# A change to a kernel

A Trainium2 kernel in raw Bass. Each change is traced through the code before it is run; then its result is given, and at the end why.

## The inputs

From the reference program:

~~~python
D_MODEL = 1024
BATCH = 1
SEQ = 256
DEPTH = 2
N_EVEN = (DEPTH + 1) // 2
N_ODD = DEPTH // 2
CONV_WIDTH = 4
NORM_EPS = 1e-6
LRU_WIDTH = D_MODEL
LRU_BLOCKS = 16
LRU_BLOCK = LRU_WIDTH // LRU_BLOCKS
LRU_C = 8.0
SSD_WIDTH = D_MODEL
SSD_HEAD_DIM = 64
SSD_HEADS = SSD_WIDTH // SSD_HEAD_DIM
SSD_GROUPS = 2
SSD_STATE = 128
SSD_CHUNK = 128
SSD_CONV_CH = SSD_WIDTH + 2 * SSD_GROUPS * SSD_STATE
REC_IN = 2 * LRU_WIDTH + SSD_WIDTH + SSD_CONV_CH + SSD_HEADS
REC_OUT = LRU_WIDTH + SSD_WIDTH
ATT_HEADS = 16
ATT_HEAD_DIM = D_MODEL // ATT_HEADS
ATT_WIDTH = ATT_HEADS * ATT_HEAD_DIM
ROPE_DIM = ATT_HEAD_DIM // 4
ROPE_THETA = 500000.0
DILATED_PATTERNS = ((128, 1), (512, 4), (2048, 16))
FFN_HIDDEN = -(-8 * D_MODEL // (3 * 256)) * 256
CHUNK = 64
Q_BLOCK = 128
MLA_HEADS = 8
MLA_Q_LORA = 512
MLA_KV_LORA = 256
MLA_NOPE = 128
MLA_ROPE = 64
MLA_V = 128
MLA_WIDTH = MLA_HEADS * MLA_V
ROPE_BASE = 10000.0
RWKV_HEAD = 64
RWKV_HEADS = D_MODEL // RWKV_HEAD
GLA_HEADS = 4
def setup_inputs(seed=0):
    out = dict(first_inputs(seed))
    for name, value in second_inputs(seed + 1).items():
        if name != "x":
            out[name + "_2"] = value
    return out
def setup_inputs(seed=0):
    import zlib
    import numpy as np
    out = dict(_drawn_inputs(seed))
    spreads = {}
    factors = {'lru_b_r': 8.0,
     'lru_b_i': 8.0,
     'att_norm': 3.026,
     'att_q_norm': 5.515,
     'att_k_norm': 5.918,
     'norm_post_2': 3.047,
     'rwkv_k_a_2': 4.559,
     'rwkv_r_k_2': 4.173}
    for name, (base, spread) in spreads.items():
        noise = np.random.default_rng([zlib.crc32(name.encode()), seed]).standard_normal(out[name].shape)
        drawn = base * np.exp(spread * noise) if base else spread * noise
        out[name] = jnp.asarray(drawn.astype(out[name].dtype))
    for name, factor in factors.items():
        out[name] = (out[name] * factor).astype(out[name].dtype)
    return out
~~~

## The kernel

This version passes the check below. Parts that the changes do not touch are left out, as marked.

~~~python
from contextlib import ExitStack
import numpy as np
import concourse.bass as bass
from concourse import mybir
F32 = mybir.dt.float32
F32R = mybir.dt.float32r
I32 = mybir.dt.int32
ALU = mybir.AluOpType
ACT = mybir.ActivationFunctionType
AX = mybir.AxisListType.X
P = 128
T = 256
TT = T // P
D = 1024
DK = D // P
# ... lines 16 to 19 left out
CH = 64
CAUSAL = P + T
# ... lines 22 to 48 left out
    chunks = np.where(k // CH <= q // CH, 0.0, 1e30)
# ... lines 50 to 70 left out
    at, n = {}, 0
    for name, a in parts.items():
        at[name] = (n, n + a.shape[1])
# ... lines 74 to 85 left out
    at, pack, row = {}, 0, 0
# ... lines 87 to 89 left out
        at[name] = (pack, row, n)
# ... lines 91 to 103 left out
        self.sem, self.counts = sem, {}
    def due(self, eng, n=1):
        k = self.counts[id(eng)] = self.counts.get(id(eng), 0) + n
        return k
# ... lines 108 to 117 left out
def program(nc, A, out, stop=None):
    with ExitStack() as ctx:
        def sem(name):
            return Count(ctx.enter_context(nc.semaphore(name)))
        def flat(x):
            return x.rearrange("p a b -> p (a b)")
# ... lines 124 to 126 left out
        with nc.sbuf_tensor("arena", [P, AR - COMMON], F32) as arena:
# ... lines 128 to 131 left out
        X_SHIFT, H_SHIFT, HIDDEN_SHIFT = (16, 16), (16, 16), (48, 48)
# ... lines 133 to 136 left out
        def buf(*shape):
            n = int(np.prod(shape))
            at = place[0]
            place[0] += n
            assert place[0] <= AR, ("the arena is too small", place[0])
            v = common[:, at:at + n] if at < COMMON else arena[:, at - COMMON:at - COMMON + n]
            if len(shape) == 2:
                v = v.rearrange("p (a b) -> p a b", a=shape[0])
            if len(shape) == 3:
                v = v.rearrange("p (a b c) -> p a b c", a=shape[0], b=shape[1])
            return v
# ... lines 148 to 154 left out
        def rounded(*shape, at=None):
            n = int(np.prod(shape))
            if at is None:
                at = aligned()
                place[0] += n
            assert COMMON <= at and at + n <= AR, ("the arena is too small", at)
            views_made[0] += 1
            with ExitStack() as room:
                if at > COMMON:
                    room.enter_context(nc.sbuf_tensor(f"below_{views_made[0]}", [P, at - COMMON], F32))
                v = room.enter_context(nc.sbuf_tensor(f"rounded_{views_made[0]}", [P, n], F32R))
            return shaped(v[:, :], shape)
# ... lines 167 to 177 left out
        def const(name):
            return cst[:, CONST_AT[name][0]:CONST_AT[name][1]]
        ident, ones, ones64, half, tri = (const(n) for n in ("ident", "ones", "ones64", "half", "tri"))
        cols = buf(PACKS * P)
        def col(name, i=0, n=1):
            name, _, l = name.partition("/")
            pack, row, rows = VEC_AT[name]
            at = pack * P + row + i + (int(l) * (rows // 2) if l else 0)
            return cols[:, at:at + n]
# ... lines 187 to 246 left out
        MX, SM = [buf(TT) for _ in range(2)], [buf(TT) for _ in range(4)]
# ... lines 248 to 256 left out
        lent = place[0]
# ... lines 258 to 260 left out
        UNIT_RAW, UNIT_LOW = zip(*[in_place(UNIT) for _ in range(RAWS)])
        assert place[0] == base + WHOLE
        M, M_LOW = in_place(DK, T)
        GT = buf(DK, T)
        XOUT = flat(M).rearrange("p (t d) -> p t d", t=TT)
        GPRE, GPOST = ([m[:, n * 8:n * 8 + 8] for m in MODS] for n in (1, 2))
        WL, GL = buf(T + 1), buf(T)
# ... lines 268 to 272 left out
        QN, KN, ZM, OM, SQM = (buf(DK, T) for _ in range(5))
        ROTM = OM[:, 0:4]
        VM = buf(TT, D)
        at_scores = place[0]
        MSC, MPR, MPT = ([buf(CAUSAL) for _ in range(n)] for n in (2, 3, 2))
        MMX, MSM = [buf(TT) for _ in range(2)], [buf(TT) for _ in range(3)]
# ... lines 279 to 295 left out
        OG_HIGH = rounded(DK, T)
        place[0] = second_base
        raw = [buf(DK, T + 1) for _ in range(3)]
        R_LOW = rounded(DK, T, at=aligned() + DK * T)
        KQ, KR_, BDF = buf(2, DK, T), buf(DK, T), buf(DK, T)
        KKDD, R = KQ[:, 0], KQ[:, 1]
        AA, SW, CC = BDF, KKDD, raw[2][:, :, 1:]
# ... lines 303 to 310 stand in the diff
        ST = [buf(DK, CH) for _ in range(2 * TT)]
        at_products = place[0]
# ... lines 313 to 315 left out
        place[0] = max(after_products, after_preparation)
        AN = [None, buf(16, CH)]
        ECEND = buf(DK, 4)
        KAI, KEPT = buf(8), buf(24)
        assert place[0] <= AR
        place[0] = after_preparation
        R_HIGH = rounded(DK, T)
# ... lines 323 to 337 left out
        KKD, V_, BONUS = (x[:, :, 0:T] for x in raw)
        KFACTOR = flat(W2).rearrange("p (a b) -> p a b", a=DK)
# ... lines 340 to 348 left out
        taken = [sem("half_taken_a"), sem("half_taken_b")]
# ... lines 350 to 354 left out
        vector_step, scalar_step = sem("vector_step_done"), sem("scalar_step_done")
# ... lines 356 to 377 left out
        decays = sem("decays")
        fronts_zeroed = sem("fronts_zeroed")
# ... lines 380 to 385 left out
        head_rms = sem("head_rms")
        head_squares = sem("head_squares")
        heads_out = sem("heads_out")
# ... lines 389 to 398 left out
        lora_gates = sem("lora_gates")
        lora_mixed = sem("lora_mixed")
        lora_ready = sem("lora_ready")
# ... lines 402 to 419 left out
        rms_ready = sem("rms_ready")
        rows_landed = sem("rows_landed")
# ... lines 422 to 427 stand in the diff
        act_squares, squares_added = sem("act_squares"), sem("squares_added")
        ssd_conv_done = sem("ssd_conv_done")
# ... lines 430 to 487 left out
        def halves(s, job):
            return (job.at + job.n + 1 - s) // 2
# ... lines 490 to 500 left out
            def through(self, more=0):
                return self.first + self.units - 1 + more
# ... lines 503 to 522 left out
        def multiply_units(job, units=None, pieces=None, after=None):
            units = list(range(job.units) if units is None else units)
            if pieces:
                first_units_by_pieces(job, *pieces)
                units = units[2:]
            for i in units:
                multiply_unit(job, i)
                if after:
                    after(i)
# ... lines 532 to 592 left out
        def high_act(through):
            while high_by_act[0] and high_by_act[0][0] <= through:
                high_parts(act, lambda to, frm: act.activation(to, frm, ACT.Copy), high_by_act[0].pop(0), unit_high_s)
        def split_v(through):
            while split_left[0] and split_left[0][0] <= through:
                u = split_left[0].pop(0)
                done = unit_high if job_of[u].high == "vector" else unit_high_s
                if done is unit_high:
                    high_parts(dve, dve.tensor_copy, u, unit_high)
                dve.wait_ge(done.sem, done.due(dve))
                raw = raw_view(job_of[u], u, UNIT_RAW)
                dve.tensor_tensor(raw_view(job_of[u], u, UNIT_LOW), raw, high_view(job_of[u], u).bitcast(F32), ALU.subtract)\
                   .then_inc(unit_low.sem, 1)
        def take_units(eng, job, step, before=None, only=None):
            for i in range(job.n) if only is None else only:
                if before:
                    before(i)
                s = (job.at + i) % 2
                eng.wait_ge(unit_used.sem, job.done(i))
                step(i, psum[s].rearrange("p (a b) -> p a b", a=2), taken[s].sem, (job.at + i) // 2)
        def high_before(job, more):
            return lambda i: high_act(job.done(i) - 1 + more)
        def split_before(job, more):
            return lambda i: split_v(job.done(i) - 1 + more)
# ... lines 617 to 622 left out
        def two(dst, i, lo=0, n=T):
            if isinstance(i, int):
                return dst[:, 2 * i:2 * i + 2, lo:lo + n]
            return dst[:, bass.ds(i * 2, 2), lo:lo + n]
# ... lines 627 to 630 left out
        def keep(dst, func, lo=0):
            return lambda i, bank, done, rounds: act.activation(two(dst, i, lo), bank, func).then_inc(done, 1)
        def keep_tokens(dst):
            return lambda i, bank, done, rounds: act.activation(tokens(dst, i), bank, ACT.Copy).then_inc(done, 1)
        def add_to_x(i, bank, done, rounds):
            dve.tensor_tensor(two(X, i), bank, two(X, i), ALU.add).then_inc(done, 1)
# ... lines 637 to 749 left out
        def head_sums_pe(sq, nt, banks, wait=True):
# ... lines 751 to 763 left out
        def softplus_v(x, a, b, c, dst, meanwhile=None):
# ... lines 765 to 834 left out
        def second_jobs(l):
# ... lines 836 to 838 left out
            ukv = A["mla_w_ukv_2"][l].rearrange("(k p) (h c) -> p k h c", p=P, c=256)
# ... lines 840 to 842 left out
            def proj(name, n, high=None, at=0):
                return Stream(n, 2 * n, HX if high else H, columns(w, IN_AT[name] + at * COLS), high=high)
            def merge(name, rhs, high=None):
                return Stream(4, 8, rhs, columns(A[name][l], 0), high=high)
# ... lines 847 to 852 left out
            def head_loads(v, kt, heads, lo, c):
                return lambda i, slot: [(slot[:, k, :].rearrange("p (h c) -> p h c", h=heads),
                                         v[:, k, i * heads:(i + 1) * heads, lo:lo + c]) for k in range(kt)]
            QX, KX = (CQ_HIGH, CQ_LOW), (CKV_HIGH, CKV_LOW)
            return {
                "cq": proj("cq", 2, "vector"), "ckv": proj("ckv", 1, "vector"),
# ... lines 859 to 861 left out
                "mz": proj("mz", 4, "vector"), "ga": proj("ga", 4, "vector"),
                "uqn": Stream(4, 4, QX, head_loads(uq, 4, 2, 0, 128), kt=4, width=COLS, high="vector", per=4),
# ... lines 864 to 871 stand in the diff
                "ro": merge("rwkv_w_o_2", (R_HIGH, R_LOW), "scalar"),
                "gv": Stream(4, 8, HX, gv_loads, kt=4, width=COLS, high="vector", by_token=True),
                "gz": proj("gz", 4, "vector"), "gc": proj("gc", 4, "scalar"),
                "go": merge("gla_w_o_2", (OG_HIGH, OG_LOW), "scalar"),
                "out": merge("w_out_2", (M_HIGH, M_LOW), "scalar"),
            }
        second = [second_jobs(l) for l in range(2)]
        at = 0
# ... lines 880 to 883 left out
        at, job_of = 0, []
# ... lines 885 to 893 left out
        def native_pieces_pe(job, ks, ready):
            s, rounds = job.at % 2, job.at // 2
            for k in ks:
                if k == 0:
                    for i in range(2):
                        pe.wait_ge(unit_landed[(job.first + i) % RAWS].sem, landed_units(job.first + i))
                    pe.wait_ge(taken[s].sem, rounds)
                pe.wait_ge(ready.sem, ready.due(pe))
                for i in range(2):
                    last = pe.matmul(psum[s][:, i * T:i * T + T], raw_view(job, job.first + i, UNIT_RAW)[:, k, :], job.rhs[:, k, :],
                                     start=(i, k) == (0, 0), stop=k == job.kt - 1, skip_group_check=True)
                    if k == job.kt - 1:
                        last.then_inc(unit_used.sem, 1)
        def attend_pe(heads, score, value, turned, taken, meanwhile):
            for i in range(heads + 4):
# ... lines 909 to 912 left out
                if 3 <= i < heads + 3:
# ... lines 914 to 916 left out
                if i >= 4:
                    pe.wait_ge(probs_turned.sem, probs_turned.due(pe))
                    bank, free, done = taken.fill()
                    pe.wait_ge(free.sem, free.due(pe))
                    pt = turned[1][(i - 4) % 2]
# ... lines 922 to 928 stand in the diff
                    dve.wait_ge(full.sem, full.due(dve))
                    dve.scalar_tensor_tensor(sc[i % 2], bank[:, 0:CAUSAL], -scale, mask, ALU.mult, ALU.add)\
                       .then_inc(free.sem, 1)
                    dve.wait_ge(free.sem, free.due(dve))
                    for t in range(TT):
                        sig = scores_ready if t else vector_step
                        dve.tensor_reduce(mx[i % 2][:, t:t + 1], sc[i % 2][:, ROWS[t]], axis=AX, op=ALU.min)\
                           .then_inc(sig.sem, 1)
                        dve.wait_ge(sig.sem, sig.due(dve))
                if 1 <= i <= heads:
                    dve.wait_ge(probs_ready.sem, probs_ready.due(dve))
                    sums = sm[(i - 1) % 3]
                    dve.reciprocal(sums, sums)\
                       .then_inc(sums_inverted.sem, 1)
                    dve.wait_ge(sums_inverted.sem, sums_inverted.due(dve))
                if i >= 4 and take:
# ... lines 945 to 950 stand in the diff
                for t in range(TT):
                    scaled_rows = pr[i % 3][:, ROWS[t]]
                    gp.tensor_scalar(scaled_rows, scaled_rows, sm[i % 3][:, t:t + 1], None, ALU.mult)\
                      .then_inc(probs_scaled.sem, 1)
        def attend_act(heads, sc, pr, pt, mx, sm, meanwhile):
            for i in range(heads + 4):
                if 3 <= i < heads + 3:
# ... lines 958 to 963 left out
                if i < heads:
                    act.wait_ge(scores_ready.sem, scores_ready.due(act))
                    n = i % 2
                    for t in range(TT):
                        sig = probs_ready if t else scalar_step
                        act.activation(pr[i % 3][:, ROWS[t]], sc[n][:, ROWS[t]], ACT.Exp, bias=mx[n][:, t:t + 1],
                            scale=-1.0, accum_out=sm[i % 3][:, t:t + 1])\
# ... lines 971 to 974 left out
        def pair_scores_of_heads_pe(p):
            pair = [vbanks.fill() for _ in range(2)]
# ... lines 977 to 1016 left out
        def attend_pairs_v():
# ... lines 1018 to 1033 left out
            def take(p):
# ... lines 1035 to 1039 left out
                dve.nop().then_inc(heads_out.sem, 1)
# ... lines 1041 to 1057 left out
        def attend_pairs_act():
            def exponentials(h):
                act.wait_ge(scores_ready.sem, scores_ready.due(act))
                for t in range(TT):
                    sig = probs_ready if t else scalar_step
                    act.activation(PR[h % 4][:, ROWS[t]], SC[h % 2][:, ROWS[t]], ACT.Exp, bias=MX[h % 2][:, t:t + 1],
                        scale=-1.0, accum_out=SM[h % 4][:, t:t + 1])\
# ... lines 1065 to 1305 left out
        def mla_pe(j, l):
# ... lines 1307 to 1314 left out
            pe.matmul(bank[:, 0:T], const("mla_rot"), KR[:, 0, :], start=True, stop=True).then_inc(done, 1)
# ... lines 1316 to 1323 left out
            for k in range(0, 4, 2):
                bank, free, done = vbanks.fill()
                pe.wait_ge(free.sem, free.due(pe))
                pe.matmul(bank, const("mla_rot"), flat(QR[:, k:k + 2, :]), start=True, stop=True).then_inc(done, 1)
# ... lines 1328 to 1331 left out
            def score(h, bank):
                for t in range(TT):
                    here = slice(t * P, t * P + P)
# ... lines 1335 to 1337 left out
            def meanwhile(i):
                if i == 1:
                    multiply_units(j["ukv"], range(1, 2))
                if i == 3:
                    for s in range(2):
                        pe.wait_ge(taken[s].sem, (j["ukv"].at + 2 + 1 - s) // 2)
# ... lines 1344 to 1356 stand in the diff
                pe.wait_ge(free.sem, free.due(pe))
            return [bank for bank, _, _ in pair], [done for _, _, done in pair]
        feat = [slice(e * CH, e * CH + CH) for e in range(2)]
        def tile_of(x, t):
            return x[:, :, t * P:t * P + P]
        def lower_scores_pe(t):
            kkd, bd = tile_of(KKDD, t), tile_of(BDF, t)
# ... lines 1364 to 1559 left out
        def lora_pair_pe(k):
            bank, done = fill_both(abanks)
            for n in range(2):
                for e in range(2):
                    last = pe.matmul(bank[e][:, n * T:n * T + T], flat(W2)[feat[e], (k + n) * P:(k + n) * P + P], WL[feat[e], 1:], start=True, stop=True)
                    if n:
# ... lines 1566 to 1582 stand in the diff
            multiply_units(j["gb0"])
            pe.wait_ge(tile_operands.sem, tile_operands.due(pe))
            chunk_tiles_pe(j)
# ... lines 1586 to 1866 left out
        def ssd_decays_v(t, through=None):
# ... lines 1868 to 2091 left out
        def scaled_halves_v(job, dst, more, only):
            def step(i, bank, done, rounds):
                dve.tensor_tensor(two(dst, i), bank, over(STAT[:, 0, :], 2, T), ALU.mult).then_inc(done, 1)
            take_units(dve, job, step, split_before(job, more), only)
            for s in range(2):
                dve.wait_ge(taken[s].sem, (job.at + only[-1] + 2 - s) // 2)
        def norm_heads_v(x, gain):
            dve.wait_ge(head_rms.sem, head_rms.due(dve))
# ... lines 2100 to 2185 left out
        def merge_v(job, tmp, more, after=None):
            def step(i, bank, done, rounds):
# ... lines 2188 to 2191 left out
                dve.tensor_tensor(two(M, i), two(M, i), tile, ALU.add).then_inc(merged.sem, 1)
# ... lines 2193 to 2196 left out
        def mix_lora_v(j, l):
            dve.wait_ge(taken[0].sem, halves(0, j["gl"]))
            dve.wait_ge(taken[1].sem, halves(1, j["gl"]))
            before = SQR[:, 0, :]
            dve.tensor_tensor(before, WL[:, 0:T], WL[:, 1:T + 1], ALU.subtract)\
               .then_inc(vector_step.sem, 1)
            dve.wait_ge(vector_step.sem, vector_step.due(dve))
            dve.scalar_tensor_tensor(before, before, col(f"rwkv_mu_2/{l}", 24), WL[:, 1:T + 1], ALU.mult, ALU.add)\
               .then_inc(vector_step.sem, 1)
            dve.wait_ge(vector_step.sem, vector_step.due(dve))
            dve.tensor_copy(WL[:, 1:T + 1], before)\
               .then_inc(lora_mixed.sem, 1)
            dve.wait_ge(lora_mixed.sem, lora_mixed.due(dve))
        def mla_v(j, l):
            n2 = lambda n: f"{n}_2/{l}"
# ... lines 2212 to 2233 left out
            for x, nt in ((KR, 1), (QR, 4)):
# ... lines 2235 to 2255 left out
                if x is KR:
# ... lines 2257 to 2261 left out
            dve.wait_ge(taken[1].sem, halves(1, j["mz"]))
            def take(h, bank, free):
                dve.tensor_tensor(OM[:, h, :], bank, ZM[:, h, :], ALU.mult)\
# ... lines 2265 to 2276 stand in the diff
            dve.wait_ge(sig.sem, sig.due(dve))
        KAPPA = float(np.exp(np.float64(-0.5)))
        def keep_v(dst, bank, free):
# ... lines 2280 to 2283 left out
        def level_v(t, n, half):
            for e in range(2):
                bank, full, free = vbanks.empty()
                dve.wait_ge(full.sem, full.due(dve))
                dve.copy_predicated(IU[t][:, half * 4:half * 4 + 4, e, 0, :], over(const(f"level{n}"), 4, CH).bitcast(I32),
# ... lines 2289 to 2297 left out
        def first_level_v(t, half):
            for e in range(2):
                bank, full, free = vbanks.empty()
                dve.wait_ge(full.sem, full.due(dve))
                mask = const("level0_upto").rearrange("p (x c) -> p x c", x=2).unsqueeze(1).to_broadcast([P, 4, 2, CH]).bitcast(I32)
# ... lines 2303 to 2312 left out
        def later_scores_v(t, half):
            for e in range(2):
                bank, full, free = vbanks.empty()
                dve.wait_ge(full.sem, full.due(dve))
                mask = const("before_upto").rearrange("p (x c) -> p x c", x=2).unsqueeze(1).to_broadcast([P, 4, 2, CH])
# ... lines 2318 to 2333 left out
        def first_inverse_values_v():
            early, late = slice(0, CH), slice(CH, P)
            pair = [vbanks.empty() for _ in range(2)]
# ... lines 2337 to 2353 left out
        def state_values_v(c):
            rows = slice(c * CH, c * CH + CH)
            for e in range(2):
                bank, full, free = vbanks.empty()
                dve.wait_ge(full.sem, full.due(dve))
                heads = slice(e * DK, e * DK + DK)
# ... lines 2360 to 2375 left out
        def tile_out_v(t):
            pair = [vbanks.empty() for _ in range(2)]
# ... lines 2378 to 2398 left out
        def norm_rows_v():
            dve.wait_ge(head_rms.sem, head_rms.due(dve))
# ... lines 2401 to 2424 left out
        def chunk_tiles_v(j):
# ... lines 2426 to 2439 left out
            dve.tensor_tensor(HX[1], H, HX[0].bitcast(F32), ALU.subtract)\
# ... lines 2441 to 2445 left out
            state_values_v(1)
            split_v(j["gq"].first)
# ... lines 2448 to 2500 stand in the diff
                dve.tensor_scalar(flat(SQR[:, k:k + 2, :]), bank, 1e-24, None, ALU.max)\
# ... lines 2502 to 2507 stand in the diff
            add_before_v(R, raw[1], receptance_mixed)
            split_v(j["v"].first + 3)
            dve.tensor_tensor(RK, R, KR_, ALU.mult)\
               .then_inc(vector_step.sem, 1)
            dve.wait_ge(vector_step.sem, vector_step.due(dve))
            split_v(j["v"].first + 4)
            dve.tensor_tensor(RK, RK, along(col(n2("rwkv_r_k"), 0, 8), DK, T), ALU.mult)\
# ... lines 2515 to 2552 stand in the diff
            dve.wait_ge(vector_step.sem, vector_step.due(dve))
            dve.memset(flat(ST[0]), 0.0)\
# ... lines 2555 to 2588 left out
        def gate_in_v(j, l):
            n2 = lambda n: f"{n}_2/{l}"
# ... lines 2591 to 2616 left out
        def gla_v(j, l):
            n2 = lambda n: f"{n}_2/{l}"
# ... lines 2619 to 2698 left out
        def layer_scales_v(l):
            n2 = lambda n: f"{n}_2/{l}"
# ... lines 2701 to 2772 left out
        def take_in_act():
            logarithms_act()
            act.dma_start(cst[:, 0:FIRST_CONST], A["const"][:, 0:FIRST_CONST]).then_inc(first_constants.sem, 16)
# ... lines 2776 to 2778 left out
        def load_rows_and_constants():
# ... lines 2780 to 2786 left out
            sp.dma_start(cst[:, FIRST_CONST:], A["const"][:, FIRST_CONST:]).then_inc(later_constants.sem, 16)
# ... lines 2788 to 2807 left out
        def keep_and_tap(raw, dst, w, b, half=0):
            def step(i, bank, done, rounds):
                i += half
                act.activation(two(raw, i, 3), bank, ACT.Copy).then_inc(done, 1)
# ... lines 2812 to 2946 left out
        def head_scales_act(through=None):
# ... lines 2948 to 2955 left out
            act.activation(flat(RS), flat(RS), ACT.Exp, scale=-0.5)\
               .then_inc(head_rms.sem, 1)
            act.wait_ge(head_rms.sem, head_rms.due(act))
# ... lines 2959 to 3001 left out
        def mla_act(j, l):
# ... lines 3003 to 3020 left out
            take_units(act, j["ga"], keep(GT, ACT.Sigmoid), high_before(j["ga"], 2))
            take_units(act, j["uqn"], keep(QN, ACT.Copy), high_before(j["uqn"], 2))
            take_units(act, j["uqr"], keep(QR, ACT.Copy), high_before(j["uqr"], 2))
            take_units(act, j["ukn"], keep(KN, ACT.Copy), high_before(j["ukn"], 2))
# ... lines 3025 to 3042 stand in the diff
                for gate, name, (bank, full, free) in zip((SW, AA), ("rwkv_w0", "rwkv_a0"), pair):
                    act.wait_ge(full.sem, full.due(act))
                    for n in range(2):
                        last = act.activation(gate[:, k + n, :], bank[:, n * T:n * T + T], ACT.Sigmoid, bias=col(n2(name), k + n))
                    last.then_inc(free.sem, 1)
                    act.wait_ge(free.sem, free.due(act))
                act.nop().then_inc(lora_gates.sem, 1)
            def keep_shares(ahead, here, mu):
                def step(i, bank, done, rounds):
                    for n in (2 * i, 2 * i + 1):
                        act.activation(ahead[:, n, 1:], bank[:, n % 2, :], ACT.Copy, scale=col(n2("rwkv_mu"), mu + n))
                        last = act.activation(here[:, n, :], bank[:, n % 2, :], ACT.Copy, scale=KEPT[:, mu + n:mu + n + 1])
# ... lines 3055 to 3074 stand in the diff
            act.activation(E1, CC, ACT.Exp, scale=-KAPPA)\
               .then_inc(scalar_step.sem, 1)
# ... lines 3077 to 3106 stand in the diff
            take_units(act, j["v"], keep_v_, only=range(2, 3))
            for k in range(0, DK, 2):
# ... lines 3109 to 3114 left out
            high_act(j["gb0"].first + 1)
            take_units(act, j["v"], keep_v_, only=range(3, 4))
            high_act(j["gb0"].first + 2)
            act.wait_ge(taken[0].sem, halves(0, j["mo"]))
            act.wait_ge(taken[1].sem, halves(1, j["mo"]))
# ... lines 3120 to 3192 left out
            act.activation(ROW_RSTD, ROW_RSTD, ACT.Exp, scale=-0.5)\
               .then_inc(head_rms.sem, 1)
            act.wait_ge(head_rms.sem, head_rms.due(act))
# ... lines 3196 to 3204 left out
        def gla_act(j, l):
# ... lines 3206 to 3232 left out
            act.activation(EL, flat(GC).rearrange("p (c t) -> p c t", t=CH)[:, :, CH - 1], ACT.Exp,
                scale=1.0 / 16)\
# ... lines 3235 to 3284 left out
        def _(_a):
# ... lines 3286 to 3293 left out
            for l in range(2):
# ... lines 3295 to 3305 left out
                def square_and_scale(i, bank, done, rounds):
                    act.activation(two(SQM, i), bank, ACT.Square).then_inc(act_squares.sem, 1)
# ... lines 3308 to 3405 left out
~~~

## The check

Each version is built for the chip and then run in the instruction-level simulator with its race detector on. The run must end, and the outputs must be finite and agree with the reference within bounds. A version can fail by a data race, a semaphore race, a deadlock, NaN or inf, wrong values, a read of memory that it has not written, or a refusal by the build. The simulator fills memory that was never written with NaN and refuses most reads of bytes that still belong to an earlier tile. The race detector takes semaphore waits and drains, with what follows from them, as order. Queue order serves between TensorE's matmuls and transposes, except in the row-tile case below; on another engine it does not order a compute instruction's write after an earlier compute instruction's read, whatever the distance. It also counts as data races, when nothing orders them, two engines on one PSUM bank and 32-partition quadrant, reads included; two matmuls from different row tiles of one tiling mode into one bank and quadrant; and two Pool instructions in which different Q7 cores both read or both write the same 16 partitions, the cores being counted from each operand's start partition. A wait on an engine's compute instruction covers its earlier compute instructions. Most reads of SBUF or PSUM bytes last written under another tensor's name are refused, padding included.

## Change 1, to the kernel above

~~~diff
--- before.py
+++ after.py
@@ -303,8 +303,11 @@
         tile_base = place[0]
         heads_of = lambda x: x.rearrange("p (h c) -> p h c", h=16)
         W2 = buf(16, P)
-        E1, E2, SQR = buf(DK, T), buf(DK, T), buf(DK, T)
+        SQR, E2, E1 = buf(DK, T), buf(DK, T), buf(DK, T)
         after_preparation = place[0]
+        om_at = after_preparation - DK * T
+        om_at += (lent + X_SHIFT[0] - om_at) % 64
+        OM_HIGH, OM_LOW = (rounded(DK, T, at=om_at + n * DK * T) for n in range(2))
         place[0] = tile_base
         INV_UB = [buf(2, 16, CH) for _ in range(TT)]
         KV_UV = [buf(2, 16, CH), flat(raw[0])[:, 0:2 * 16 * CH].rearrange("p (x h c) -> p x h c", x=2, h=16)]
@@ -422,6 +425,7 @@
         scores_ready = sem("scores_ready")
         rows_out, rows_squared, rows_summed = sem("rows_out"), sem("rows_squared"), sem("rows_summed")
         receptance_mixed = sem("receptance_mixed")
+        heads_high, heads_split = sem("heads_high"), sem("heads_split")
         rows_normed, rows_turned = sem("rows_normed"), sem("rows_turned")
         second_begins = sem("second_begins")
         squares_ready = sem("squares_ready")
@@ -864,8 +868,7 @@
                 "uqr": Stream(2, 2, QX, head_loads(uq, 4, 4, 128, 64), kt=4, width=COLS, high="vector", per=4),
                 "ukn": Stream(4, 2, KX, head_loads(ukv, 2, 4, 0, 128), kt=2, width=2 * COLS, high="vector", per=2),
                 "ukv": Stream(4, 2, KX, head_loads(ukv, 2, 4, 128, 128), kt=2, width=2 * COLS, high="vector", per=2, by_token=True),
-                "mo": merge("mla_w_o_2", OM),
-                "k": proj("k", 4, "scalar"), "r": proj("r", 4, "scalar"), "v": proj("v", 4, "scalar"),
+                "k": proj("k", 4, "scalar"), "mo": merge("mla_w_o_2", (OM_HIGH, OM_LOW), "scalar"), "r": proj("r", 4, "scalar"), "v": proj("v", 4, "scalar"),
                 "gb0": proj("gb", 2, "scalar"), "gb1": proj("gb", 1, at=2), "gb2": proj("gb", 1, at=3),
                 "rz0": proj("rz", 2), "rz1": proj("rz", 1, "scalar", at=2), "rz2": proj("rz", 1, "scalar", at=3),
                 "gq": proj("gq", 2, "scalar"), "gk": proj("gk", 2, "scalar"),
@@ -922,7 +925,7 @@
                     pe.matmul(bank[:, 0:T], value(i - 4, 0), pt[:, 0:T], start=True, stop=False)
                     pe.matmul(bank[:, P:T], value(i - 4, 1), pt[:, T:CAUSAL], start=False, stop=True).then_inc(done, 1)
                 meanwhile(i)
-        def attend_v(heads, scale, mask, sc, mx, sm, take):
+        def attend_v(heads, scale, mask, sc, mx, sm, take, meanwhile):
             for i in range(heads + 4):
                 if i < heads:
                     bank, full, free = vbanks.empty()
@@ -945,6 +948,7 @@
                     bank, full, free = vbanks.empty()
                     dve.wait_ge(full.sem, full.due(dve))
                     take(i - 4, bank[:, 0:T], free)
+                meanwhile(i)
         def attend_g(heads, pr, sm):
             for i in range(heads):
                 gp.wait_ge(sums_inverted.sem, sums_inverted.due(gp))
@@ -1344,13 +1348,9 @@
                 if i == 7:
                     pe.wait_ge(taken[0].sem, halves(0, j["ukv"]))
                     pe.wait_ge(taken[1].sem, halves(1, j["ukv"]))
-                if i == 9:
-                    native_pieces_pe(j["mo"], range(4), heads_out)
-                if i == 10:
-                    native_pieces_pe(j["mo"], range(4, 6), heads_out)
+                if i in (9, 10):
+                    multiply_units(j["k"], range(i - 9, i - 8))
             attend_pe(8, score, lambda h, s: VM[:, s, h * P:h * P + P], (MPR, MPT), vbanks, meanwhile)
-            native_pieces_pe(j["mo"], range(6, 8), heads_out)
-            multiply_units(j["mo"], range(2, 8))
         def fill_both(banks):
             pair = [banks.fill() for _ in range(2)]
             for _, free, _ in pair:
@@ -1566,17 +1566,19 @@
                         last.then_inc(done[e], 1)
         def rwkv_pe(j):
             pe.wait_ge(layer_raw.sem, layer_raw.due(pe, DK))
-            multiply_units(j["k"], range(1))
+            multiply_units(j["k"], range(2, 5))
             pe.wait_ge(lora_ready.sem, lora_ready.due(pe))
             pe.wait_ge(lora_weights.sem, lora_weights.due(pe, 32))
             lora_pair_pe(0)
-            for i in range(1, 4):
+            for i in range(5, 8):
                 multiply_units(j["k"], range(i, i + 1))
-                lora_pair_pe(2 * i)
-            multiply_units(j["k"], range(4, 8))
-            multiply_units(j["r"], range(6))
+                lora_pair_pe(2 * i - 8)
+            pe.wait_ge(heads_out.sem, heads_out.due(pe, 8))
+            pe.wait_ge(heads_split.sem, heads_split.due(pe, 2))
+            multiply_units(j["mo"])
+            multiply_units(j["r"], range(2))
             head_sums_pe(SQR, DK, vbanks)
-            multiply_units(j["r"], range(6, 8))
+            multiply_units(j["r"], range(2, 8))
             multiply_units(j["v"], range(6))
             head_sums_pe(RK, DK, abanks)
             multiply_units(j["v"], range(6, 8))
@@ -2265,12 +2267,37 @@
                    .then_inc(free.sem, 1)
                 dve.wait_ge(free.sem, free.due(dve))
                 dve.nop().then_inc(heads_out.sem, 1)
-            attend_v(8, 192 ** -0.5, const("chunks"), MSC, MMX, MSM, take)
-            mix_lora_v(j, l)
-            dve.wait_ge(taken[0].sem, halves(0, j["ga"]))
-            dve.wait_ge(taken[1].sem, halves(1, j["ga"]))
+            def meanwhile(i):
+                if i == 8:
+                    begin_delta_v(l)
+                    split_v(j["k"].first)
+                if i == 9:
+                    split_v(j["k"].first + 1)
+                if i == 10:
+                    split_v(j["k"].first + 2)
+                    low_heads_v(slice(0, 6))
+                    split_v(j["k"].first + 3)
+            attend_v(8, 192 ** -0.5, const("chunks"), MSC, MMX, MSM, take, meanwhile)
+            low_heads_v(slice(6, 8))
+        def low_heads_v(heads):
+            dve.wait_ge(heads_high.sem, heads_high.due(dve))
+            dve.tensor_tensor(OM_LOW[:, heads, :], OM[:, heads, :], OM_HIGH[:, heads, :].bitcast(F32), ALU.subtract)\
+               .then_inc(heads_split.sem, 1)
+        def begin_delta_v(l):
+            dve.tensor_scalar(KEPT, col(f"rwkv_mu_2/{l}", 0, 24), -1.0, 1.0, ALU.mult, ALU.add)\
+               .then_inc(vector_step.sem, 1)
+            dve.wait_ge(vector_step.sem, vector_step.due(dve))
+            dve.tensor_scalar(KAI, col(f"rwkv_k_a_2/{l}", 0, 8), -1.0, 1.0, ALU.mult, ALU.add)\
+               .then_inc(vector_step.sem, 1)
+            dve.wait_ge(vector_step.sem, vector_step.due(dve))
+            for x in raw:
+                sig = fronts_zeroed if x is raw[2] else vector_step
+                dve.memset(x[:, :, 0:1], 0.0)\
+                   .then_inc(sig.sem, 1)
+                dve.wait_ge(sig.sem, sig.due(dve))
+        def gate_heads_v(j, only):
             take_units(dve, j["mo"], lambda i, bank, done, rounds:
-                  dve.tensor_tensor(two(M, i), bank, two(GT, i), ALU.mult).then_inc(done, 1), split_before(j["mo"], 2))
+                  dve.tensor_tensor(two(M, i), bank, two(GT, i), ALU.mult).then_inc(done, 1), None, only)
         def add_before_v(dst, src, sig):
             dve.tensor_tensor(dst, dst, src[:, :, 0:T], ALU.add)\
                .then_inc(sig.sem, 1)
@@ -2448,53 +2475,50 @@
             tile_out_v(1)
         def rwkv_v(j, l):
             n2 = lambda n: f"{n}_2/{l}"
-            dve.wait_ge(taken[0].sem, halves(0, j["mo"]))
-            dve.wait_ge(taken[1].sem, halves(1, j["mo"]))
-            dve.tensor_scalar(KEPT, col(n2("rwkv_mu"), 0, 24), -1.0, 1.0, ALU.mult, ALU.add)\
-               .then_inc(vector_step.sem, 1)
-            dve.wait_ge(vector_step.sem, vector_step.due(dve))
-            for x in raw:
-                sig = fronts_zeroed if x is raw[2] else vector_step
-                dve.memset(x[:, :, 0:1], 0.0)\
-                   .then_inc(sig.sem, 1)
-                dve.wait_ge(sig.sem, sig.due(dve))
-            dve.tensor_scalar(KAI, col(n2("rwkv_k_a"), 0, 8), -1.0, 1.0, ALU.mult, ALU.add)\
-               .then_inc(vector_step.sem, 1)
-            dve.wait_ge(vector_step.sem, vector_step.due(dve))
-            split_v(j["k"].first + 3)
-            for i in range(4):
-                split_v(j["k"].first + 4 + i)
+            def scans(pair):
                 dve.wait_ge(lora_gates.sem, lora_gates.due(dve))
-                for k in (2 * i, 2 * i + 1):
+                for k in (2 * pair, 2 * pair + 1):
                     dve.tensor_tensor_scan(CC[:, k, :], const("run"), SW[:, k, :], 0.0, ALU.mult, ALU.add)\
                        .then_inc(vector_step.sem, 1)
                     dve.wait_ge(vector_step.sem, vector_step.due(dve))
+            split_v(j["k"].first + 4)
+            mix_lora_v(j, l)
+            split_v(j["k"].first + 6)
+            scans(0)
+            split_v(j["k"].through())
+            scans(1)
+            split_v(j["mo"].first)
+            scans(2)
+            split_v(j["mo"].first + 2)
+            dve.wait_ge(taken[0].sem, halves(0, j["k"]))
+            dve.wait_ge(taken[1].sem, halves(1, j["k"]))
+            add_before_v(KR_, raw[0], vector_step)
+            scans(3)
+            split_v(j["mo"].first + 3)
             dve.tensor_tensor(SW, CC, SW, ALU.subtract)\
                .then_inc(cumulated.sem, 1)
             dve.wait_ge(cumulated.sem, cumulated.due(dve))
-            split_v(j["r"].first)
-            for k in range(DK):
-                dve.tensor_scalar(KFACTOR[:, k, :], AA[:, k, :], col(n2("rwkv_k_a"), k), KAI[:, k:k + 1], ALU.mult, ALU.add)\
-                   .then_inc(vector_step.sem, 1)
-                kfactors = vector_step.due(dve)
-            split_v(j["r"].first + 2)
-            dve.wait_ge(taken[0].sem, halves(0, j["k"]))
-            dve.wait_ge(taken[1].sem, halves(1, j["k"]))
-            add_before_v(KR_, raw[0], vector_step)
-            split_v(j["r"].first + 3)
+            dve.wait_ge(taken[0].sem, halves(0, j["ga"]))
+            dve.wait_ge(taken[1].sem, halves(1, j["ga"]))
+            gate_heads_v(j, range(1))
+            split_v(j["mo"].first + 5)
             dve.tensor_tensor(KKD, KR_, along(col(n2("rwkv_k_k"), 0, 8), DK, T), ALU.mult)\
                .then_inc(vector_step.sem, 1)
             dve.wait_ge(vector_step.sem, vector_step.due(dve))
-            split_v(j["r"].first + 4)
+            gate_heads_v(j, range(1, 2))
+            split_v(j["mo"].through())
             dve.tensor_tensor(SQR, KKD, KKD, ALU.mult)\
                .then_inc(head_squares.sem, 1)
             dve.wait_ge(head_squares.sem, head_squares.due(dve))
-            split_v(j["r"].first + 6)
-            dve.wait_ge(vector_step.sem, kfactors)
+            gate_heads_v(j, range(2, 3))
+            split_v(j["r"].first)
+            dve.wait_ge(lora_gates.sem, lora_gates.due(dve))
             dve.tensor_tensor(KR_, KR_, KFACTOR, ALU.mult)\
                .then_inc(vector_step.sem, 1)
             dve.wait_ge(vector_step.sem, vector_step.due(dve))
-            split_v(j["r"].through())
+            split_v(j["r"].first + 1)
+            gate_heads_v(j, range(3, 4))
+            split_v(j["r"].first + 3)
             for k in range(0, DK, 2):
                 bank, full, free = vbanks.empty()
                 dve.wait_ge(full.sem, full.due(dve))
@@ -2502,6 +2526,20 @@
                    .then_inc(free.sem, 1)
                 dve.wait_ge(free.sem, free.due(dve))
             dve.nop().then_inc(guarded_squares.sem, 1)
+            split_v(j["r"].first + 5)
+            dve.wait_ge(head_rms.sem, head_rms.due(dve))
+            dve.tensor_tensor(KKD, KKD, SQR, ALU.mult)\
+               .then_inc(vector_step.sem, 1)
+            dve.wait_ge(vector_step.sem, vector_step.due(dve))
+            split_v(j["r"].first + 6)
+            dve.tensor_tensor(BDF, KKD, AA, ALU.mult)\
+               .then_inc(vector_step.sem, 1)
+            dve.wait_ge(vector_step.sem, vector_step.due(dve))
+            split_v(j["v"].first + 1)
+            dve.wait_ge(decays.sem, decays.due(dve))
+            dve.scalar_tensor_tensor(KKDD, KKD, -1.0, SW, ALU.mult, ALU.mult)\
+               .then_inc(vector_step.sem, 1)
+            dve.wait_ge(vector_step.sem, vector_step.due(dve))
             split_v(j["v"].first + 2)
             dve.wait_ge(taken[0].sem, halves(0, j["r"]))
             dve.wait_ge(taken[1].sem, halves(1, j["r"]))
@@ -2515,38 +2553,25 @@
                .then_inc(head_squares.sem, 1)
             dve.wait_ge(head_squares.sem, head_squares.due(dve))
             split_v(j["v"].first + 5)
-            dve.wait_ge(head_rms.sem, head_rms.due(dve))
-            dve.tensor_tensor(KKD, KKD, SQR, ALU.mult)\
+            dve.tensor_tensor(BDF, BDF, E2, ALU.mult)\
                .then_inc(vector_step.sem, 1)
             dve.wait_ge(vector_step.sem, vector_step.due(dve))
             split_v(j["v"].first + 6)
-            dve.tensor_tensor(BDF, KKD, AA, ALU.mult)\
+            dve.tensor_tensor(R, R, E1, ALU.mult)\
                .then_inc(vector_step.sem, 1)
             dve.wait_ge(vector_step.sem, vector_step.due(dve))
             split_v(j["v"].through())
-            dve.wait_ge(decays.sem, decays.due(dve))
-            dve.tensor_tensor(R, R, E1, ALU.mult)\
-               .then_inc(vector_step.sem, 1)
-            dve.wait_ge(vector_step.sem, vector_step.due(dve))
-            split_v(j["gb0"].first)
-            dve.scalar_tensor_tensor(KKDD, KKD, -1.0, SW, ALU.mult, ALU.mult)\
-               .then_inc(vector_step.sem, 1)
-            dve.wait_ge(vector_step.sem, vector_step.due(dve))
-            split_v(j["gb0"].first + 1)
-            dve.tensor_tensor(BDF, BDF, E2, ALU.mult)\
+            dve.tensor_tensor(KR_, KR_, E2, ALU.mult)\
+               .then_inc(vector_step.sem, 1)
+            dve.wait_ge(vector_step.sem, vector_step.due(dve))
+            dve.tensor_copy(ECEND, E1.rearrange("p k (c t) -> p k c t", t=CH)[:, :, :, CH - 1])\
                .then_inc(vector_step.sem, 1)
             dve.wait_ge(vector_step.sem, vector_step.due(dve))
             split_v(j["gb0"].first + 2)
-            dve.tensor_tensor(KR_, KR_, E2, ALU.mult)\
-               .then_inc(vector_step.sem, 1)
-            dve.wait_ge(vector_step.sem, vector_step.due(dve))
-            split_v(j["gb0"].through())
-            dve.tensor_copy(ECEND, E1.rearrange("p k (c t) -> p k c t", t=CH)[:, :, :, CH - 1])\
-               .then_inc(vector_step.sem, 1)
-            dve.wait_ge(vector_step.sem, vector_step.due(dve))
             dve.wait_ge(taken[0].sem, halves(0, j["v"]))
             dve.wait_ge(taken[1].sem, halves(1, j["v"]))
             add_before_v(V_, raw[2], vector_step)
+            split_v(j["gb0"].through())
             dve.wait_ge(bonus_sums.sem, bonus_sums.due(dve, 4))
             dve.tensor_tensor(BONUS, RK, V_, ALU.mult)\
                .then_inc(vector_step.sem, 1)
@@ -3025,18 +3050,22 @@
             take_units(act, j["ukv"], keep_tokens(VM), high_before(j["ukv"], 2), only=range(2))
             def meanwhile(i):
                 if i == 2:
-                    take_units(act, j["ukv"], keep_tokens(VM), high_before(j["ukv"], 2), only=range(2, 4))
+                    take_units(act, j["ukv"], keep_tokens(VM), high_before(j["ukv"], 0), only=range(2, 4))
+                if 8 <= i <= 10:
+                    high_act(j["k"].first + i - 8)
+                if i == 10:
+                    high_heads_act(slice(0, 6), 6)
+            def high_heads_act(heads, n):
+                act.wait_ge(heads_out.sem, heads_out.due(act, n))
+                act.activation(OM_HIGH[:, heads, :], OM[:, heads, :], ACT.Copy)\
+                   .then_inc(heads_high.sem, 1)
             attend_act(8, MSC, MPR, MPT, MMX, MSM, meanwhile)
+            high_act(j["k"].first + 4)
+            high_heads_act(slice(6, 8), 2)
         def rwkv_act(j, l):
             n2 = lambda n: f"{n}_2/{l}"
-            act.wait_ge(taken[j["mo"].at % 2].sem, j["mo"].at // 2 + 1)
             act.dma_start(flat(W2)[0:64, 0:D], A["rwkv_w2_2"][l]).then_inc(lora_weights.sem, 16)
             act.dma_start(flat(W2)[64:128, 0:D], A["rwkv_a2_2"][l]).then_inc(lora_weights.sem, 16)
-            act.wait_ge(lora_mixed.sem, lora_mixed.due(act))
-            act.activation(WL[0:64, 1:], WL[0:64, 1:], ACT.Tanh)\
-               .then_inc(lora_ready.sem, 1)
-            act.wait_ge(lora_ready.sem, lora_ready.due(act))
-            high_act(j["k"].first + 2)
             act.wait_ge(fronts_zeroed.sem, fronts_zeroed.due(act))
             def lora_pair_act(k):
                 pair = [abanks.empty() for _ in range(2)]
@@ -3055,20 +3084,34 @@
                     last.then_inc(done, 1)
                 return step
             keep_k, keep_r, keep_v_ = keep_shares(raw[0], KR_, 8), keep_shares(raw[1], R, 0), keep_shares(raw[2], V_, 16)
-            high_act(j["k"].first + 3)
+            high_act(j["k"].first + 5)
+            take_units(act, j["k"], keep_k, only=range(1))
+            act.wait_ge(heads_split.sem, heads_split.due(act, 2))
+            take_units(act, j["k"], keep_k, only=range(1, 2))
+            act.wait_ge(lora_mixed.sem, lora_mixed.due(act))
+            act.activation(WL[0:64, 1:], WL[0:64, 1:], ACT.Tanh)\
+               .then_inc(lora_ready.sem, 1)
+            act.wait_ge(lora_ready.sem, lora_ready.due(act))
+            high_act(j["k"].first + 6)
             lora_pair_act(0)
-            high_act(j["k"].first + 4)
-            take_units(act, j["k"], keep_k, only=range(1))
+            high_act(j["k"].through())
             lora_pair_act(2)
-            high_act(j["k"].first + 5)
+            take_units(act, j["k"], keep_k, only=range(2, 3))
+            high_act(j["mo"].first)
             lora_pair_act(4)
-            high_act(j["k"].first + 6)
-            take_units(act, j["k"], keep_k, only=range(1, 2))
+            high_act(j["mo"].first + 2)
+            take_units(act, j["k"], keep_k, only=range(3, 4))
             lora_pair_act(6)
-            high_act(j["k"].through())
-            take_units(act, j["k"], keep_k, only=range(2, 3))
-            high_act(j["r"].first + 2)
-            take_units(act, j["k"], keep_k, only=range(3, 4))
+            def key_factors_act(ks):
+                for k in ks:
+                    act.activation(KFACTOR[:, k, :], AA[:, k, :], ACT.Identity, bias=KAI[:, k:k + 1], scale=col(n2("rwkv_k_a"), k))\
+                       .then_inc(scalar_step.sem, 1)
+                act.wait_ge(scalar_step.sem, scalar_step.due(act, len(ks)))
+            high_act(j["mo"].first + 3)
+            key_factors_act(range(4))
+            high_act(j["mo"].first + 4)
+            key_factors_act(range(4, 8))
+            act.nop().then_inc(lora_gates.sem, 1)
             high_act(j["r"].first + 3)
             logarithms_act()
             act.wait_ge(cumulated.sem, cumulated.due(act))
@@ -3077,30 +3120,30 @@
             act.wait_ge(scalar_step.sem, scalar_step.due(act))
             high_act(j["r"].first + 4)
             take_units(act, j["r"], keep_r, only=range(1))
-            high_act(j["r"].first + 6)
-            act.activation(E2, CC, ACT.Exp, scale=KAPPA)\
-               .then_inc(scalar_step.sem, 1)
-            act.wait_ge(scalar_step.sem, scalar_step.due(act))
-            take_units(act, j["r"], keep_r, only=range(1, 2))
-            high_act(j["r"].through())
-            take_units(act, j["r"], keep_r, only=range(2, 3))
-            high_act(j["v"].first + 1)
             act.wait_ge(guarded_squares.sem, guarded_squares.due(act))
             act.activation(flat(SQR), flat(SQR), ACT.Ln)\
                .then_inc(scalar_step.sem, 1)
             act.wait_ge(scalar_step.sem, scalar_step.due(act))
-            high_act(j["v"].first + 2)
-            take_units(act, j["r"], keep_r, only=range(3, 4))
-            high_act(j["v"].first + 3)
+            high_act(j["r"].first + 5)
             act.activation(flat(SQR), flat(SQR), ACT.Exp, scale=-0.5)\
                .then_inc(head_rms.sem, 1)
             act.wait_ge(head_rms.sem, head_rms.due(act))
+            high_act(j["r"].first + 6)
+            take_units(act, j["r"], keep_r, only=range(1, 2))
+            act.activation(E2, CC, ACT.Exp, scale=KAPPA)\
+               .then_inc(scalar_step.sem, 1)
+            act.wait_ge(scalar_step.sem, scalar_step.due(act))
+            high_act(j["r"].through())
+            take_units(act, j["r"], keep_r, only=range(2, 3))
+            high_act(j["v"].first + 1)
+            act.activation(flat(SW), flat(SW), ACT.Exp, scale=-KAPPA)\
+               .then_inc(decays.sem, 1)
+            act.wait_ge(decays.sem, decays.due(act))
+            high_act(j["v"].first + 2)
+            take_units(act, j["r"], keep_r, only=range(3, 4))
             high_act(j["v"].first + 4)
             act.wait_ge(receptance_mixed.sem, receptance_mixed.due(act))
             take_units(act, j["v"], keep_v_, only=range(1))
-            act.activation(flat(SW), flat(SW), ACT.Exp, scale=-KAPPA)\
-               .then_inc(decays.sem, 1)
-            act.wait_ge(decays.sem, decays.due(act))
             high_act(j["v"].first + 6)
             take_units(act, j["v"], keep_v_, only=range(1, 2))
             high_act(j["v"].through())
~~~

### Trace

1. The hunks in order.
 - Layout: `SQR, E2, E1` swaps two places. `OM_HIGH, OM_LOW` are rounded views starting on E1's bytes.
 - Semaphores: `heads_high`, `heads_split`.
 - Jobs: "mo" moves after "k" and becomes a split stream on `(OM_HIGH, OM_LOW)`.
 - `attend_v` gets `meanwhile`.
 - `mla_pe`: "k" units 0 and 1 run in trips 9 and 10, and the native "mo" pieces go.
 - `rwkv_pe`: "k" from unit 2, then "mo", with "r" split 2 + 6.
 - `mla_v`: `begin_delta_v` at trip 8, `low_heads_v` twice, `gate_heads_v`.
 - `rwkv_v`: reordered, KFACTOR removed.
 - `mla_act`: high parts of OM.
 - `rwkv_act`: reordered, KFACTOR added.

2. Layout, in floats from `second_base`. `raw` takes 3*8*257 = 6168 and `aligned()` adds 8, so KQ ends at 10272, KR_ at 12320 and BDF at 14368. If `tile_base` follows directly, W2 ends at 16416, SQR at 18464, E2 at 20512, and E1 at 22560, which is `after_preparation`. OM_HIGH covers 20512+pad to 22560+pad, and OM_LOW the next 2048, with pad from 0 to 63. SQR is now outside both, so `before = SQR[:, 0, :]` in `mix_lora_v` cannot touch the live OM parts. E2 ends at or before the place where OM_HIGH begins.

3. Can KEPT and KAI, written at trip 8, be destroyed by OM_LOW at trip 10? INV_UB 4096, one KV_UV buffer 2048 and ST 2048 make 8192 from `tile_base`, equal to `after_preparation`, so `at_products` is the same address. KAI lies at `max(after_products, after_preparation)` + 1024 + 32. It clears OM_LOW if the products take more than about 1 KiB of floats. The product lines are left out, so this stays open without evidence against it. The space limit is asserted in `rounded`, and the total cannot be formed.

4. `begin_delta_v` at trip 8 zeroes the first column of each `raw` row. Scores are only issued for `i < heads`, and DVE has waited on `full` for head 7 in trip 7, so QN and KN are dead. ZM heads 5 to 7 are still needed by `take`. ZM lies 4096 floats after QN. The lines placing QN are left out. ZM is clear of `raw` if at least 2072 floats (query and key latents and rotary parts) precede QN. Not shown to overlap.

5. New semaphore counts per layer. `heads_out` gets 8 nops. ACT takes `due(act, 6)` then `due(act, 2)`; PE takes 8. `heads_high` gets two increments and DVE waits once in each `low_heads_v`. `heads_split` gets two, and PE and ACT each use `due(..., 2)`. `lora_gates` gets four from pairs and one from `act.nop()` after the key factors; DVE waits four times in `scans` and once before `KR_*KFACTOR`. `fronts_zeroed` stays one. All balance.

6. Producers of the new operands. `act.activation(OM_HIGH[...], OM[...], ACT.Copy)` follows `heads_out`, whose nop follows DVE's wait on `free`. `tensor_tensor(OM_LOW...)` follows `heads_high`. Heads 0:6 and 6:8 cover all eight. The form matches `HX[1]`, a subtract with a `bitcast(F32)` operand. PE waits for both before `multiply_units(j["mo"])`. Each view is written under its own name before it is read.

7. Attention, deadlock test. ACT makes the high part of "k" unit 0 no later than trip 8, DVE splits it in trip 8, and PE multiplies it in trip 9. Unit 1 is a trip later on all three. In trip 10 DVE's `low_heads_v(slice(0, 6))` needs ACT's high copy, which needs `heads_out` 6. That comes from `take(5)` in DVE's trip 9. No cycle. The ukv take over `range(2)` with `more` 2 may reach k's first unit early. That unit needs only its weights and a slot last used by an earlier unit. No cycle is shown there either.

8. RWKV start. PE runs k2 to k4. k4 needs k's take 0 on ACT, which follows `high_act(first + 5)` and itself needs k0 and k1 finished. DVE splits k4, mixes lora, and ACT does Tanh after take 1 (k2, k3). PE pair 0 follows `lora_ready`. For i = 5, 6, 7 the pairs are 2*i-8 = 2, 4, 6. DVE's scans 0 to 3 consume them while its splits stay ahead of PE. The ACT order of highs k6, k7, mo0, mo2 keeps up.

9. "mo" middle and end. PE unit 4 needs half 0 taken: `gate_heads_v(j, range(1))` runs after `split_v(mo.first + 3)`, so units 0 and 1 can finish. Gate 1 needs units 2 and 3, and gate 2 needs 4 and 5, after the split through unit 7. r0 and r1 then precede the head sums. DVE splits r0 and r1, gates half 3 and splits to r3 before emptying `vbanks`. ACT takes r0 before waiting on `guarded_squares`. The chain runs to the end: splits r5, r6, v1 each wait for an ACT high part that needs nothing DVE does after that split.

10. E1 against live OM_HIGH: ACT writes E1 after `high_act(j["r"].first + 3)` and `cumulated`. The latter alone only follows split mo+3. The former prepares unit mo+11; reuse of a high slot should wait for an earlier unit's `unit_used`, and with four slots that is exactly mo+7, the last reader. `high_parts` and the slot count are left out. The placement fits this order.

11. Data of the new arithmetic. KFACTOR by ACT is AA*scale + KAI, the same formula as the removed DVE line. KAI precedes `fronts_zeroed`, AA is waited per pair, and W2's last matmul reader is covered by the pair's `full`. BDF overwrites AA after the fifth `lora_gates`. E2 now precedes `decays`, so BDF*E2, R*E1 and KR_*E2 are ordered. `keep_v_` overwrites CC only after ACT's own E1, E2 and waits. KKDD overwrites SW after `decays`.

12. Could take k0 on ACT hit OM while DVE still reads heads 6:8? It writes raw[0] and KR_[0:2], at 10272 to 10784, before the `heads_split` wait. The second take, KR_[2:4], follows that wait. OM lies 6144 after QN, whose start is left out. The wait between the two takes fits OM's tail overlapping only the later half, but that cannot be computed. The W2 load follows `heads_out` 8, after which the attention buffers are no longer read.

13. Weighing: counts balance, the engine orders have no cycle, and every moved read has a producer wait. The riskiest access is the write of E1 over OM_HIGH, which `high_act(j["r"].first + 3)` appears to order. Next come the early KR_ write and KEPT beside OM_LOW; if either failed, it would be a data race or a refused read. On the printed lines a pass is the likelier forecast.

Verdict before the run: it passes the check (chance of passing: 64 in 100).

### Result

The version failed with a data race.

~~~text
RaceCondition: Single-core race (core 0)
READ(arena) without proper synchronization with prior op WRITE(arena) which is DVE instruction #838, but this READ is only synchronized with DVE instructions through #837.
Prior Instruction I-16262 : DVE TensorTensor wait:S[full_for_vector_2]>=25 out=[dt.float32@arena_set+29328:[[43793, 128], [1, 256]]] in=[dt.float32@bank4_set:[[512, 128], [1, 256]], dt.float32@arena_set+27280:[[43793, 128], [1, 256]]] op=AluOpType.mult  update:S[vector_emptied_2]++1
Current Instruction I-19720 : ACT Activation wait:S[heads_out]>=6 out=[dt.float32r@rounded_26_set:[[2048, 128], [1, 1536]]] in=[dt.float32@arena_set+28048:[[43793, 128], [1, 1536]], 0, 1, 0] func=ActivationFunctionType.Copy  update:S[heads_high]++1
~~~

## Trying a fix

The current instruction is ACT's copy of heads 0 to 5: 1536 elements from 28048, waiting `heads_out` >= 6. The prior one is DVE's write at 29328 = 28048 + 5*256, head 5 of OM. ACT is ordered only through #837, so the wait did not order #838. `attend_pairs_v` also has `dve.nop().then_inc(heads_out.sem, 1)`; sixteen heads likely give eight earlier increments. `due` counts per engine, and `heads_out.due(act, n)` starts ACT at zero, so old increments satisfy 6. Step 5 balanced only the MLA layer. A fresh count is needed, but the build has no semaphore left. `heads_split` belongs to MLA alone. With its nops there, DVE's order is heads 0 to 6, first low part, head 7, second low part: ACT waits 6, 9, 10; PE waits 10.

~~~diff
--- before.py
+++ after.py
@@ -1574,6 +1574,5 @@
                 multiply_units(j["k"], range(i, i + 1))
                 lora_pair_pe(2 * i - 8)
-            pe.wait_ge(heads_out.sem, heads_out.due(pe, 8))
-            pe.wait_ge(heads_split.sem, heads_split.due(pe, 2))
+            pe.wait_ge(heads_split.sem, heads_split.due(pe, 10))
             multiply_units(j["mo"])
             multiply_units(j["r"], range(2))
@@ -2267,5 +2266,5 @@
                    .then_inc(free.sem, 1)
                 dve.wait_ge(free.sem, free.due(dve))
-                dve.nop().then_inc(heads_out.sem, 1)
+                dve.nop().then_inc(heads_split.sem, 1)
             def meanwhile(i):
                 if i == 8:
@@ -3057,10 +3056,10 @@
                     high_heads_act(slice(0, 6), 6)
             def high_heads_act(heads, n):
-                act.wait_ge(heads_out.sem, heads_out.due(act, n))
+                act.wait_ge(heads_split.sem, heads_split.due(act, n))
                 act.activation(OM_HIGH[:, heads, :], OM[:, heads, :], ACT.Copy)\
                    .then_inc(heads_high.sem, 1)
             attend_act(8, MSC, MPR, MPT, MMX, MSM, meanwhile)
             high_act(j["k"].first + 4)
-            high_heads_act(slice(6, 8), 2)
+            high_heads_act(slice(6, 8), 3)
         def rwkv_act(j, l):
             n2 = lambda n: f"{n}_2/{l}"
@@ -3087,5 +3086,5 @@
             high_act(j["k"].first + 5)
             take_units(act, j["k"], keep_k, only=range(1))
-            act.wait_ge(heads_split.sem, heads_split.due(act, 2))
+            act.wait_ge(heads_split.sem, heads_split.due(act, 1))
             take_units(act, j["k"], keep_k, only=range(1, 2))
             act.wait_ge(lora_mixed.sem, lora_mixed.due(act))
~~~

The first six increments are heads 0 to 5, so ACT's first copy follows head 5's write; the ninth is head 7, before the second copy. The first low part waits on `heads_high`, so it cannot count early. Each layer gives ten, and ACT takes 6 + 3 + 1 while PE takes 10. No semaphore is added, and `heads_out` loses eight on both sides. The overlays of E1, KR_ and KEPT remain unproved and could hide another race. Chance of passing: 70 in 100.

The patched version passed the check.

The pass bears out that ACT's wait was met early. It cures the fault: ACT's first copy follows head 5, its second head 7, and no overlap is given up. "A fresh count is needed" is too strong: counting the earlier increments in ACT's targets, in each layer, would also do. Nothing printed shows that the build has no semaphore left. The eight rests on left-out calls, but the patch does not use it. The patched version was not run on a chip.

## Why change 1 failed

A wait for at least a count orders an engine only after the increments that make up the count, and `due` keeps that count per engine, from 0. Head 5's nop is the sixth of this block, yet the wait `heads_out`>=6 in the message did not order head 5's write, so increments from elsewhere helped to meet it. The other printed increment is in `attend_pairs_v`, whose calls are left out. Before the change PE alone waited in `mla_pe`, through `native_pieces_pe`, likely level with the semaphore. A chip is exposed too: the Trainium skill's architecture overview says engines synchronize only through semaphores, so ACT can copy an OM head not yet written.

The trace in hindsight. Step 5's "`heads_out` gets 8 nops" is true of each layer of `mla_v`, but "All balance" is wrong. It assumed that ACT's count began level with the semaphore, with no ACT wait on `heads_out` printed before the change and another printed place that increments it.

Step 6 repeats it: "follows `heads_out`, whose nop follows DVE's wait on `free`" holds only if the target counts this block's nops. Step 7's "That comes from `take(5)` in DVE's trip 9" fails for the same reason, though its finding of no cycle stands. Step 12's "The W2 load follows `heads_out` 8" fails too: ACT's target of 8 was likely reached before `mla_v` began. In the patched version the ACT wait ahead of that load does include head 7.

Step 10's "four slots" was assumed; the count is not printed. Step 11's data checks are not contradicted. Step 13's "counts balance" and "every moved read has a producer wait" carry the same error, and its ranking put first E1 over OM_HIGH, which the message does not concern and which the patched version passes with.

To carry over. When a wait's target is a running count kept per engine, find every increment of that semaphore in the whole program that can land before the one the wait is for. Check that the target counts them, at the engine's first wait and at later ones, or that another wait gives the order.
